# A change to a kernel

A Trainium2 kernel in Tile for eight cores. Each change is traced through the code before it is run; then its result is given, and at the end why.

## The inputs

From the reference program:

~~~python
D_MODEL = 1024
BATCH = 1
SEQ = 1024
DEPTH = 1
D_MIX = D_MODEL
D_CONV = D_MIX // 2
N_CONV_HEADS = 8
CONV_WIDTH = 31
D_POOL = D_MIX - D_CONV
POOL_WINDOWS = (2, 4, 8, 16)
N_POOL_GROUPS = len(POOL_WINDOWS)
POOL_GROUP_DIM = D_POOL // N_POOL_GROUPS
D_IN = 2 * D_CONV + D_POOL
D_FF = 2816
FFN_CONV_WIDTH = 3
EPS = 1e-6
kernel_name = "hybrid_conformer_pool_convffn_block"
_drawn_inputs = setup_float32
def setup_float32(seed: int = 0) -> dict:
    key = jax.random.key(0)
    ks = jax.random.split(key, 17)
    f32 = jnp.float32
    L = DEPTH
    def nrm(k, shape, scale):
        return jax.random.normal(k, shape, f32) * scale
    return {
        "x": jax.random.normal(ks[0], (BATCH, SEQ, D_MODEL), f32),
        "norm_mix_g": 1.0 + nrm(ks[1], (L, D_MODEL), 0.05),
        "w_in": nrm(ks[2], (L, D_MODEL, D_IN), D_MODEL ** -0.5),
        "conv_a_w": nrm(ks[3], (L, CONV_WIDTH, D_CONV), CONV_WIDTH ** -0.5),
        "conv_a_b": nrm(ks[4], (L, D_CONV), 0.02),
        "ln_a_g": 1.0 + nrm(ks[5], (L, D_CONV), 0.05),
        "ln_a_b": nrm(ks[6], (L, D_CONV), 0.02),
        "pool_w": nrm(ks[7], (L, N_POOL_GROUPS, POOL_GROUP_DIM, POOL_GROUP_DIM), POOL_GROUP_DIM ** -0.5),
        "pool_scale": 1.0 + nrm(ks[8], (L, D_POOL), 0.1),
        "w_out": nrm(ks[9], (L, D_MIX, D_MODEL), D_MIX ** -0.5),
        "norm_ffn_g": 1.0 + nrm(ks[10], (L, D_MODEL), 0.05),
        "w_up": nrm(ks[11], (L, D_MODEL, 2 * D_FF), D_MODEL ** -0.5),
        "conv_f_w": nrm(ks[12], (L, FFN_CONV_WIDTH, D_FF), FFN_CONV_WIDTH ** -0.5),
        "conv_f_b": nrm(ks[13], (L, D_FF), 0.02),
        "w_down": nrm(ks[14], (L, D_FF, D_MODEL), D_FF ** -0.5),
        "norm_final_g": 1.0 + nrm(ks[15], (D_MODEL,), 0.05),
    }
def setup_float32(seed=0):
    import zlib
    import numpy as np
    out = dict(_drawn_inputs(seed))
    spreads = {}
    factors = {'conv_a_b': 3.925, 'ln_a_b': 7.258, 'conv_f_b': 6.64}
    for name, (base, spread) in spreads.items():
        noise = np.random.default_rng([zlib.crc32(name.encode()), seed]).standard_normal(out[name].shape)
        drawn = base * np.exp(spread * noise) if base else spread * noise
        out[name] = __import__('jax').numpy.asarray(drawn.astype(out[name].dtype))
    for name, factor in factors.items():
        out[name] = (out[name] * factor).astype(out[name].dtype)
    return out
def setup_inputs():
    return {k: jnp.asarray(v).astype(jnp.bfloat16) for k, v in setup_float32(0).items()}
~~~

## The kernel

This version passes the check below. Parts that the changes do not touch are left out, as marked.

~~~python
import ml_dtypes
import numpy as np
from concourse import mybir, bass
from concourse.masks import make_identity
from concourse.replica_groups import get_cc_xor_peer_info
BF = mybir.dt.bfloat16
F32 = mybir.dt.float32
ACT = mybir.ActivationFunctionType
ALU = mybir.AluOpType
ET = mybir.EngineType
EPS = 1e-6
WINDOWS = (2, 4, 8, 16)
FFH = 1408
NT = 11
TABW = 2 * 288
# ... lines 16 to 25 left out
def _table():
    t = np.zeros((8, 128, TABW), np.float32)
    for r in range(8):
        first = r < 2
        for gs in range(2):
            w = WINDOWS[2 * (r % 2) + gs]
            base = 288 * gs
            for o in range(-2, 256):
# ... lines 34 to 36 left out
                for s in range(o - w + 1, o + 1):
# ... lines 38 to 43 left out
                    elif s < 128:
# ... lines 45 to 49 left out
def _masks():
    t = np.ones((8, 128, 2), np.float32)
    t[0:2, :, 0] = 0.0
    t[0, :, 1] = 0.0
    return t.reshape(8 * 128, 2)
def kernel(tc, ins, outs):
    nc = tc.nc
    PE = nc.tensor
    V = nc.vector
    A = nc.scalar
    G = nc.gpsimd
    SP = nc.sync
    tab_d = nc.inline_tensor(_table(), name="postab")
    msk_d = nc.inline_tensor(_masks(), name="posmask")
    with (
        tc.tile_pool(name="sb", bufs=1) as sb,
        tc.tile_pool(name="ps", bufs=1, space=bass.MemoryType.PSUM) as ps,
        tc.manual_schedule(engines={ET.PE, ET.DVE, ET.Activation, ET.Pool, ET.SP}),
    ):
        def bank(i, shape, dt=F32, name=None):
            return ps.tile(shape, dt, tag=f"b{i}", name=name or f"bk{i}")
        def peer(arm, x):
            p = get_cc_xor_peer_info(arm.logical, x, node_id_4=arm.node_id_4)
            return dict(pid=p.peer_pid, routing_id=p.peer_routing_id, dma_engine_mask=p.peer_dma_mask)
        def rows(nm):
            return ins[nm][0].rearrange("(k p) -> k p", p=128)
        def after(dma, inst):
            tc.add_manual_dep(dma.ins, inst.ins.name, mybir.DependencyInfo(mybir.DependencyClass.Sync, mybir.DependencyReason.DATA), reason="load pacing")
        def mm(out, lhsT, rhs, start, stop):
            return PE.matmul(out, lhsT, rhs, start=start, stop=stop, skip_group_check=True)
        def scaled(eng, out, in_, col):
            if eng is A:
                return A.activation(out, in_, ACT.Copy, scale=col)
            return eng.tensor_scalar(out=out, in0=in_, scalar1=col, scalar2=None, op0=ALU.mult)
        ident = sb.tile([128, 128], BF, name="ident")
        make_identity(nc, ident[:])
        vt0 = sb.tile([8, 128], BF, name="vt0")
        vt1 = sb.tile([64, 128], BF, name="vt1")
        vt2 = sb.tile([62, 128], BF, name="vt2")
        A.dma_start(out=vt0[:], in_=rows("norm_mix_g"))
        A.dma_start(out=vt2[:], in_=ins["conv_a_w"][0].rearrange("k (c p) -> (k c) p", p=128))
        A.preload_act_table_set("silu_and_others")
        small = [(0, "norm_ffn_g", 8), (8, "conv_a_b", 2), (10, "pool_scale", 2), (12, "ln_a_g", 4), (16, "ln_a_b", 4), (20, "conv_f_b", 11)]
        for r0, nm, n in small:
            G.dma_start(out=vt1[r0:r0 + n, :], in_=rows(nm))
        G.dma_start(out=vt1[31:64, :], in_=ins["conv_f_w"][0].rearrange("k (c p) -> (k c) p", p=128))
        pid = SP.partition_id()
        xp = sb.tile([128, 2, 1024], BF, name="xp")
        xh = sb.tile([32, 1024], BF, name="xh")
        SP.dma_start(out=xp[:, 0, :], in_=ins["x"][0, bass.ds((pid // 2) * 256, 128), :])
        SP.dma_start(out=xp[:, 1, :], in_=ins["x"][0, bass.ds((pid // 2) * 256 + 128, 128), :])
        SP.dma_start(out=xh[:], in_=ins["x"][0, bass.ds((((pid // 2) + 3) % 4) * 256 + 224, 32), :])
        xhq = sb.tile([128, 256], BF, name="xhq")
        SP.dma_start(out=xhq[:], in_=ins["x"][0, bass.ds((((pid // 2) + 3) % 4) * 256 + 224, 32), :].rearrange("t (q c) -> (t q) c", q=4))
        tabm = sb.tile([128, 2], F32, name="tabm")
        w_in = sb.tile([128, 8, 3, 256], BF, name="w_in", tag="wbig")
        wi = ins["w_in"][0].rearrange("(k p) n -> p k n", p=128)
        hs = pid % 2
        for j, c in ((0, 512), (1, 0), (2, 1024)):
            for k in (0, 4):
                SP.dma_start(out=w_in[:, k:k + 4, j, :], in_=wi[:, k:k + 4, bass.ds(hs * 256 + c, 256)])
            if j == 0:
                SP.dma_start(out=tabm[:], in_=msk_d[bass.ds(pid * 128, 128), :])
        tab = sb.tile([128, TABW], BF, name="tab")
        SP.dma_start(out=tab[:], in_=tab_d[bass.ds(pid * 128, 128), :])
        pw = sb.tile([128, 2, 128], BF, name="pw")
        SP.dma_start(out=pw[:], in_=ins["pool_w"][0].rearrange("g c d -> c g d"))
        xo = sb.tile([128, 1024], BF, name="xo")
        xo2 = sb.tile([2, 1024], BF, name="xo2")
        SP.dma_start(out=xo[:], in_=ins["x"][0, bass.ds(pid * 128, 128), :])
        SP.dma_start(out=xo2[:], in_=ins["x"][0, bass.ds(((pid + 7) % 8) * 128 + 126, 2), :])
        w_out = sb.tile([128, 8, 1024], BF, name="w_out", tag="wout")
        wo = ins["w_out"][0].rearrange("(k p) n -> p k n", p=128)
        SP.dma_start(out=w_out[:, 4:6, :], in_=wo[:, bass.ds(hs * 2 + 4, 2), :])
        SP.dma_start(out=w_out[:, 6:8, :], in_=wo[:, bass.ds(6 - hs * 2, 2), :])
        SP.dma_start(out=w_out[:, 0:2, :], in_=wo[:, bass.ds(hs * 2, 2), :])
        SP.dma_start(out=w_out[:, 2:4, :], in_=wo[:, bass.ds(2 - hs * 2, 2), :])
        half = pid // 4
        wu = ins["w_up"][0].rearrange("(k p) n -> p k n", p=128)
        wg = sb.tile([128, 8, FFH], BF, name="wg")
# ... lines 130 to 136 stand in the diff
                if only is None or q == only:
# ... lines 138 to 145 stand in the diff
        vp = V.partition_id()
        hv, hgv = vp % 2, vp // 4
        ha = A.partition_id() % 2
        o512 = sb.tile([128, 128], BF, name="o512")
        V.memset(o512[:], 1.0 / 512)
        o1024 = sb.tile([128, 1], BF, name="o1024")
        V.memset(o1024[:], 1.0 / 1024)
        onesf = sb.tile([128, 128], F32, name="onesf")
        V.memset(onesf[:], 1.0)
        mhalf = sb.tile([128, 3], F32, name="mhalf")
        V.memset(mhalf[:], -0.5)
# ... lines 157 to 164 stand in the diff
        T4 = sb.tile([128, 4, 32], F32, name="T4")
        E4 = sb.tile([128, 32], F32, name="E4")
        V.tensor_reduce(out=E4[:], in_=ident[:].rearrange("p (t q) -> p t q", q=4), axis=mybir.AxisListType.X, op=ALU.add)
        V.tensor_copy(T4[:], E4[:].unsqueeze(1).broadcast_to([128, 4, 32]))
        x1z = sb.tile([128, 8, 2, 128], BF, name="x1z")
        V.memset(x1z[:], 0.0)
        yr = sb.tile([128, 4, 130], BF, name="yr")
# ... lines 172 to 181 stand in the diff
                for _ in range(n):
                    PE.matmul(t[:], wz[:, 0:128], wz[:], start=True, stop=True)
            warm(7, 4, "warm0")
            gmp = bank(4, [128, 8], BF, "gmp")
            PE.transpose(gmp[:], vt0[:], ident[0:8, 0:8])
            warm(6, 1, "warm0b")
            gm = sb.tile([128, 8], F32, name="gm")
            V.tensor_copy(gm[:], gmp[:])
            wps = bank(3, [128, 4, 62], F32, "wps")
            for s in range(4):
                for j in range(4):
                    mm(wps[32 * s:32 * s + 32, j, :], vt2[:, 32 * j:32 * j + 32], ident[0:62, 0:62], j == 0, True)
            for s in range(4):
                q0 = 1 if s == 3 else 0
                k0 = 23 - 8 * s + q0
                A.activation(Wp[32 * s:32 * s + 32, :, :, q0:8].rearrange("p j c q -> p j q c"),
                             wps[32 * s:32 * s + 32, :, 2 * k0:2 * (k0 + 8 - q0)].rearrange("p j (q c) -> p j q c", c=2), ACT.Copy, scale=0.5)
            S = sb.tile([128, 4, 16, 32], BF, name="S")
            def build(j):
                G.tensor_tensor(
                    out=S[:, j, :, :], in0=eye4[:].unsqueeze(1).broadcast_to([128, 16, 32]),
                    in1=Wp[:, j, :, :].rearrange("p c q -> p (c q)").unsqueeze(2).broadcast_to([128, 16, 32]), op=ALU.mult)
            warm(7, 1, "warm1")
            pt = [bank(i, [128, 3, 288], BF, f"pt{i}") for i in range(3)]
            for c0, cn, src in ((32, 128, xp[:, 0, :]), (160, 128, xp[:, 1, :]), (0, 32, xh[:])):
                for k in range(8):
                    PE.transpose(pt[k // 3][:, k % 3, c0:c0 + cn], src[:, k * 128:k * 128 + 128], ident[0:cn, 0:cn])
            warm(7, 1, "warm2")
            junk = sb.tile([128, 1024], BF, name="junk")
            ss = sb.tile([128, 3], F32, name="ss")
            for b in range(2):
                A.activation(junk[:], xp[:, b, :], ACT.Square, scale=1.0 / 32, accum_out=ss[:, b:b + 1])
            ssq = sb.tile([128, 1], F32, name="ssq")
            A.activation(junk[:, 0:256], xhq[:], ACT.Square, scale=1.0 / 32, accum_out=ssq[:])
            build(0)
            build(1)
            ms = sb.tile([128, 3], F32, name="ms")
            rs = sb.tile([128, 3], F32, name="rs")
            hT = sb.tile([128, 8, 288], BF, name="hT")
            ig = [bank(4 + m, [128, 288], F32, f"ig{m}") for m in range(2)]
            iv = [bank(6 + m, [128, 288], F32, f"iv{m}") for m in range(2)]
            ssp = bank(3, [128, 1], F32, "ssp")
            for k in range(8):
                scaled(V, hT[:, k, :], pt[k // 3][:, k % 3, :], gm[:, k:k + 1])
                for m in range(2):
                    mm(ig[m][:], w_in[:, k, 0, m * 128:m * 128 + 128], hT[:, k, :], k == 0, k == 7)
                if k == 1:
                    mm(ssp[:], T4[:].rearrange("p q c -> p (q c)"), ssq[:], True, True)
                if k == 4:
                    V.tensor_scalar(out=ms[:, 0:2], in0=ss[:, 0:2], scalar1=EPS, scalar2=None, op0=ALU.add)
                    V.tensor_scalar(out=ms[:, 2:3], in0=ssp[:], scalar1=EPS, scalar2=None, op0=ALU.add)
                    G.tensor_tensor(out=rs[:], in0=ms[:], in1=mhalf[:], op=ALU.pow)
            build(2)
            build(3)
            hg = G.partition_id() // 4
            dgx = sb.tile([128, 288], F32, name="dgx")
            V.tensor_scalar(out=dgx[:, 32:160], in0=ident[:], scalar1=rs[:, 0:1], scalar2=None, op0=ALU.mult)
            V.tensor_scalar(out=dgx[:, 160:288], in0=ident[:], scalar1=rs[:, 1:2], scalar2=None, op0=ALU.mult)
            V.tensor_scalar(out=dgx[0:32, 0:32], in0=ident[0:32, 0:32], scalar1=rs[0:32, 2:3], scalar2=tabm[0:32, 0:1], op0=ALU.mult, op1=ALU.mult)
            def val(m):
                for k in range(8):
                    mm(iv[m][:], w_in[:, k, 1, m * 128:m * 128 + 128], hT[:, k, :], k == 0, k == 7)
            pvp = bank(2, [128, 64], BF, "pvp")
            PE.transpose(pvp[:], vt1[:], ident[0:64, 0:64])
            pv = sb.tile([128, 64], F32, name="pv")
            V.tensor_copy(pv[:], pvp[:])
            gf = pv[:, 0:8]
            cab, psc = pv[:, 8:10], pv[:, 10:12]
            cfb, cfw = pv[:, 20:31], pv[:, 31:64]
            gfb = sb.tile([128, 5, 130], BF, name="gfb")
            G.tensor_copy(gfb[:], gf[:, 3:8].unsqueeze(2).broadcast_to([128, 5, 130]))
            rb = bank(3, [128, 288], F32, "rb")
            mm(rb[:, 32:288], onesf[:], dgx[:, 32:288], True, False)
            mm(rb[:, 0:32], onesf[0:32, :], dgx[0:32, 0:32], False, True)
            rbs = sb.tile([128, 288], F32, name="rbs")
# ... lines 257 to 263 stand in the diff
                V.tensor_tensor(out=gn[:, m, :], in0=ig[m][:], in1=rbs[:], op=ALU.mult)
# ... lines 265 to 299 stand in the diff
                for q in range(8):
# ... lines 301 to 351 stand in the diff
                return yo[:, c, :] if c < 2 else yr[:, c - 2, :]
            def stats(cts, first):
                for b, c0 in ((0, 0), (1, 2)):
                    for i in range(2):
                        for c in cts:
                            t = yq[:, c, :] if i else yc(c)
                            mm(st[:, 2 * i + b:2 * i + b + 1], t[:, c0:c0 + 128], o512[:, 0:1], first, c == 3)
# ... lines 359 to 388 stand in the diff
                A.activation(ym[:, c, :], z[:, c, :], ACT.Silu, bias=lnb[:, c:c + 1], scale=lng[:, c:c + 1])
            for c in range(4):
                proj(c, ym[:, c, :], c == 3)
            x1b = sb.tile([128, 8, 130], BF, name="x1b")
            for m in range(3):
                scaled(A, h2[:, 0, m, :], pxs(m), gf[:, m:m + 1])
            V.tensor_tensor(out=h2[:, 0, 3:6, :], in0=px[1][:], in1=gfb[:, 0:3, :], op=ALU.mult)
            sent = V.tensor_tensor(out=h2[:, 0, 6:8, :], in0=px[2][:, 0:2, :], in1=gfb[:, 3:5, :], op=ALU.mult)
            load_up(4, 2, sent, only=1)
            for arm in tc.SwitchCoreId([ET.Pool], n=128):
                cc.remote_dma(h2[:, 1, :, :], h2[:, 0, :, :], remote_sem=cc.sems[2], **peer(arm, 4))
            cc.wait_inc(cc.sems[2], 8, acquire=[h2[:, 1, :, :]])
            sq = sb.tile([128, 8, 130], BF, name="sq")
            A.copy(x1b[:, 0:3, :], px[0][:])
            V.tensor_copy(x1b[:, 3:6, :], px[1][:])
            V.tensor_copy(x1b[:, 6:8, :], px[2][:, 0:2, :])
            A.activation(sq[:, 0:3, :], x1b[:, 0:3, :], ACT.Square)
            A.activation(sq[:, 3:8, :], x1b[:, 3:8, :], ACT.Square)
            aT = sb.tile([128, NT, 2, 128], BF, name="aT")
            pgs, pls = {}, {}
            def up(i, o):
                for k in range(8):
                    mm(pgs[i][:, o, :], wg[:, k, i * 128:i * 128 + 128], h2[:, o, k, :], k == 0 and o.start == 0, k == 7)
                for k in range(8):
                    mm(pls[i][:, o, :], wv[:, k, i * 128:i * 128 + 128], h2[:, o, k, 2:130], k == 0 and o.start == 0, k == 7)
            def up_banks(i):
                bg, bl = (0, 1) if i == 2 else (4 + (i + (i > 2)) % 2, 6 + (i + (i > 2)) % 2)
                pgs[i] = bank(bg, [128, 2, 130], F32, f"pg{i}")
                pls[i] = bank(bl, [128, 2, 128], F32, f"pl{i}")
            for i in range(3):
                up_banks(i)
            up(0, slice(0, 1))
            up(1, slice(0, 1))
            st2 = bank(3, [128, 2], F32, "st2")
            for m in range(8):
                for b, c0 in ((0, 0), (1, 2)):
                    mm(st2[:, b:b + 1], sq[:, m, c0:c0 + 128], o1024[:], m == 0 and b == 0, m == 7)
            v2 = sb.tile([128, 2], F32, name="v2")
            V.tensor_scalar(out=v2[:], in0=st2[:], scalar1=EPS, scalar2=None, op0=ALU.add)
            r2 = sb.tile([128, 2], F32, name="r2")
            G.tensor_tensor(out=r2[:], in0=v2[:], in1=mhalf[:, 0:2], op=ALU.pow)
            dg2 = sb.tile([128, 130], F32, name="dg2")
# ... lines 431 to 455 stand in the diff
                b, c, w = pieces[n]
                pd[n] = bank((0, 1, 2, 3, 4)[n], [128, w], F32, f"pd{n}")
                for m in range(w // 128):
                    mm(pd[n][:, m * 128:m * 128 + 128], x1z[:, c // 128 + m, b, :], ident[:], m == 0, False)
            T = {}
            def tiles(i):
                T[i] = dict(
                    gs=sb.tile([128, 2, 130], F32, name=f"gs_{i}", tag="gs", bufs=3),
                    t0=sb.tile([128, 2, 128], F32, name=f"t0_{i}", tag="t0", bufs=3),
                    t1=sb.tile([128, 2, 128], F32, name=f"t1_{i}", tag="t1", bufs=2),
                    sg=sb.tile([128, 2, 128], BF, name=f"sg_{i}", tag="sg", bufs=2),
                    vb=sb.tile([128, 2, 128], BF, name=f"vb_{i}", tag="vb", bufs=3))
            def value(i):
                A.copy(T[i]["vb"][:], pls[i][:])
            def gate(i):
                gs, t0 = T[i]["gs"], T[i]["t0"]
                V.tensor_tensor(out=gs[:], in0=pgs[i][:], in1=rbF[:], op=ALU.mult)
                scaled(A, t0[:], gs[:, :, 0:128], cfw[:, i:i + 1])
            def taps(i):
                gs, t0, t1, sg, vb = (T[i][n] for n in ("gs", "t0", "t1", "sg", "vb"))
                V.scalar_tensor_tensor(out=t1[:], in0=gs[:, :, 1:129], scalar=cfw[:, 11 + i:12 + i], in1=t0[:], op0=ALU.mult, op1=ALU.add)
                V.scalar_tensor_tensor(out=t1[:], in0=gs[:, :, 2:130], scalar=cfw[:, 22 + i:23 + i], in1=t1[:], op0=ALU.mult, op1=ALU.add)
                A.activation(sg[:], t1[:], ACT.Silu, bias=cfb[:, i:i + 1])
                last = i == NT - 1
                eng, h = (V, hgv) if last else (G, hg)
                for o, c in ((0, h * 64), (1, 64 - h * 64)):
                    src = pls[i][:, o, :] if last else vb[:, o, :]
                    eng.tensor_tensor(out=aT[:, i, :, bass.ds(c, 64)], in0=sg[:, o, :].rearrange("p (b t) -> p b t", b=2),
# ... lines 484 to 594 stand in the diff
~~~

## The check

Each version is built for the chip and then run in the instruction-level simulator with its race detector on. The run must end, and the outputs must be finite and agree with the reference within bounds. A version can fail by a data race, a semaphore race, a deadlock, NaN or inf, wrong values, a read of memory that it has not written, or a refusal by the build. The simulator fills memory that was never written with NaN and refuses most reads of bytes that still belong to an earlier tile. Tile gives a tile its slot at its first write; tiles of one tag take their slots in the order in which the code first writes them, while other ready work may be reordered; a deadlock over slots is found when the kernel is built.

## Change 1, to the kernel above

~~~diff
--- before.py
+++ after.py
@@ -130,7 +130,7 @@
         wv = sb.tile([128, 8, FFH], BF, name="wv")
         wd = sb.tile([128, NT, 1024], BF, name="wd", tag="wbig")
         wdd = ins["w_down"][0].rearrange("(k p) n -> p k n", p=128)
-        gfin = sb.tile([128, 1024], BF, name="gfin")
+        gfin = sb.tile([128, 512], BF, name="gfin")
         def load_up(c0, cn, inst=None, only=None):
             s, n = c0 * 128, cn * 128
             for q, (w, o) in enumerate(((wg, 0), (wv, 2816))):
@@ -138,8 +138,9 @@
                     d = SP.dma_start(out=w[:, :, s:s + n], in_=wu[:, :, bass.ds(half * FFH + (o + s), n)])
                     if inst is not None:
                         after(d, inst)
-        def load_down(c0, cn):
-            SP.dma_start(out=wd[:, c0:c0 + cn, :], in_=wdd[:, c0:c0 + cn, :])
+        def load_down(j, c0, cn):
+            col = (1 - half) * 512 if j == 0 else half * 512
+            SP.dma_start(out=wd[:, c0:c0 + cn, j * 512:j * 512 + 512], in_=wdd[:, c0:c0 + cn, bass.ds(col, 512)])
         load_up(0, 2, only=0)
         wz = sb.tile([128, 512], BF, name="wz")
         V.memset(wz[:], 0.0)
@@ -157,8 +158,6 @@
         Wp = sb.tile([128, 4, 2, 8], F32, name="Wp")
         V.memset(Wp[:], 0.0)
         R = sb.tile([128, 4, 2, 288], BF, name="R")
-        for s in range(1, 4):
-            V.memset(R[32 * s:32 * s + 32, :, :, 0:8 * s], 0.0)
         eye4 = sb.tile([128, 32], BF, name="eye4")
         for s in range(4):
             V.tensor_copy(eye4[32 * s:32 * s + 32, :], ident[32 * s:32 * s + 32, 32 * s:32 * s + 32])
@@ -172,10 +171,10 @@
         ysend = sb.tile([128, 4, 130], BF, name="ysend")
         h2 = sb.tile([128, 2, 8, 130], BF, name="h2")
         rbF = sb.tile([128, 2, 130], F32, name="rbF")
-        precv = sb.tile([128, 2, 1024], BF, name="precv")
-        every = sb.tile([128, 4, 2, 1024], BF, name="every")
-        psend = sb.tile([128, 2, 1024], BF, name="psend")
-        ob = sb.tile([128, 2, 1024], BF, name="ob")
+        precv = sb.tile([128, 2, 512], BF, name="precv")
+        psend = sb.tile([128, 2, 512], BF, name="psend")
+        every = sb.tile([128, 4, 2, 2, 257], F32, name="every")
+        snd = sb.tile([128, 2, 257], F32, name="snd")
         with tc.collective(replica_groups=[list(range(8))], shared_outs=[yr[:], h2[:], rbF[:], precv[:], every[:]], sems=11) as cc:
             def warm(b, n, name):
                 t = bank(b, [128, 512], F32, name)
@@ -257,7 +256,8 @@
             A.copy(rbs[:], rb[:])
             val(0)
             val(1)
-            hh = sb.tile([128, 2, 288], BF, name="hh")
+            hh = sb.tile([128, 2, 289], BF, name="hh")
+            V.memset(hh[:, :, 0:1], 0.0)
             gn = sb.tile([128, 2, 288], F32, name="gn")
             vr = sb.tile([128, 2, 288], F32, name="vr")
             for m in range(2):
@@ -265,35 +265,30 @@
                 A.activation(gn[:, m, :], gn[:, m, :], ACT.Tanh, scale=0.5)
             def glu(m):
                 V.tensor_tensor(out=vr[:, m, :], in0=iv[m][:], in1=rbs[:], op=ALU.mult)
-                V.scalar_tensor_tensor(out=hh[:, m, :], in0=gn[:, m, :], scalar=1.0, in1=vr[:, m, :], op0=ALU.add, op1=ALU.mult)
-            def spread(m, who):
-                for s in range(4):
-                    for j in range(4):
-                        o = R[32 * s:32 * s + 32, j, m, 8 * s:288]
-                        i = hh[32 * j:32 * j + 32, m, 0:288 - 8 * s]
-                        e = who[s * 4 + j]
-                        if e == "A":
-                            A.copy(o, i)
-                        else:
-                            (G if e == "G" else V).tensor_copy(o, i)
-            pn = [bank(0, [128, 256], F32, "pn0"), bank(1, [128, 256], F32, "pn1"), bank(4, [128, 256], F32, "pn2")]
+                V.scalar_tensor_tensor(out=hh[:, m, 1:289], in0=gn[:, m, :], scalar=1.0, in1=vr[:, m, :], op0=ALU.add, op1=ALU.mult)
+            def spread(m, banks):
+                for j in range(4):
+                    t = bank(banks[j], [128, 265], F32, f"sel{m}{j}")
+                    for s in range(4):
+                        mm(t[32 * s:32 * s + 32, :], ident[:, 32 * j:32 * j + 32], hh[:, m, 24 - 8 * s:289 - 8 * s], True, True)
+                    if j % 2:
+                        A.copy(R[:, j, m, 23:288], t[:])
+                    else:
+                        V.tensor_copy(R[:, j, m, 23:288], t[:])
+            pn = [bank(2, [128, 256], F32, "pn0"), bank(3, [128, 256], F32, "pn1"), bank(4, [128, 256], F32, "pn2")]
             xn = sb.tile([128, 3, 256], BF, name="xn")
-            glu(0)
-            spread(0, "VAVGVAVVVAVGVAVG")
-            glu(1)
-            for b in range(2):
+            def pnorm(b):
                 for k in range(8):
                     mm(pn[b][:], hT[:, k, 32 + 128 * b:160 + 128 * b], w_in[:, k, 2, :], k == 0, k == 7)
-            for kk in range(2):
-                for j in range(4):
-                    mm(pn[2][32 * j:32 * j + 32, :], hT[:, 4 * kk + j, 0:32], w_in[:, 4 * kk + j, 2, :], kk == 0, kk == 1)
+            glu(0)
+            glu(1)
+            spread(0, (0, 1, 2, 3))
+            pnorm(0)
             scaled(A, xn[:, 0, :], pn[0][:], rs[:, 0:1])
-            spread(1, "VAVGVAVVVGVGVVVG")
-            scaled(A, xn[:, 1, :], pn[1][:], rs[:, 1:2])
-            scaled(A, xn[:, 2, :], pn[2][:], rs[:, 2:3])
-            pc = [bank(6 + i, [128, 258], F32, f"pc{i}") for i in range(2)]
-            pb = [bank(2 + i, [128, 258], F32, f"pb{i}") for i in range(2)]
-            pm = [bank(4 + i, [128, 258], F32, f"pm{i}") for i in range(2)]
+            spread(1, (4, 5, 0, 1))
+            pc = [bank(7 - i, [128, 258], F32, f"pc{i}") for i in range(2)]
+            pb = [bank(i, [128, 258], F32, f"pb{i}") for i in range(2)]
+            pm = [bank(5 - i, [128, 258], F32, f"pm{i}") for i in range(2)]
             dT = sb.tile([128, 2, 258], BF, name="dT")
             yo = sb.tile([128, 4, 130], BF, name="yo")
             def conv(ct):
@@ -301,51 +296,27 @@
                     for j in range(4):
                         mm(pc[ct][32 * j:32 * j + 32, :], S[:, j, ct * 8 + q, :], R[:, j, ct, 23 + q:281 + q], q == 0, q == 7)
             conv(0)
-            for g in range(2):
-                b0 = 288 * g
-                gc = slice(g * 128, g * 128 + 128)
-                mm(pb[g][:, 0:17], xn[:, 2, gc], tab[:, b0:b0 + 17], True, False)
-                mm(pb[g][:, 2:145], xn[:, 0, gc], tab[:, b0 + 17:b0 + 160], False, False)
-                mm(pb[g][:, 130:258], xn[:, 1, gc], tab[:, b0 + 160:b0 + 288], False, True)
+            conv(1)
             V.tensor_scalar(out=ysend[:, 0, :], in0=pc[0][:, bass.ds(128 - hv * 128, 130)], scalar1=cab[:, 0:1], scalar2=None, op0=ALU.add)
-            A.copy(dT[:, 0, :], pb[0][:])
-            V.tensor_copy(dT[:, 1, :], pb[1][:])
-            conv(1)
-            for g in range(2):
-                mm(pm[g][:], pw[:, g, :], dT[:, g, :], True, True)
             A.activation(ysend[:, 1, :], pc[1][:, bass.ds(128 - ha * 128, 130)], ACT.Identity, bias=cab[:, 1:2])
             for arm in tc.SwitchCoreId([ET.Pool], n=128):
                 cc.remote_dma(yr[:, 0:2, :], ysend[:, 0:2, :], remote_sem=cc.sems[0], **peer(arm, 1))
             cc.wait_inc(cc.sems[0], 16, acquire=[yr[:, 0:2, :]])
-            scaled(V, ysend[:, 2, :], pm[0][:, bass.ds(128 - hv * 128, 130)], psc[:, 0:1])
-            scaled(A, ysend[:, 3, :], pm[1][:, bass.ds(128 - ha * 128, 130)], psc[:, 1:2])
-            for arm in tc.SwitchCoreId([ET.Pool], n=128):
-                cc.remote_dma(yr[:, 2:4, :], ysend[:, 2:4, :], remote_sem=cc.sems[1], **peer(arm, 1))
-            cc.wait_inc(cc.sems[1], 16, acquire=[yr[:, 2:4, :]])
             V.tensor_scalar(out=yo[:, 0, :], in0=pc[0][:, bass.ds(hv * 128, 130)], scalar1=cab[:, 0:1], scalar2=None, op0=ALU.add)
             A.activation(yo[:, 1, :], pc[1][:, bass.ds(ha * 128, 130)], ACT.Identity, bias=cab[:, 1:2])
-            scaled(V, yo[:, 2, :], pm[0][:, bass.ds(hv * 128, 130)], psc[:, 0:1])
-            scaled(A, yo[:, 3, :], pm[1][:, bass.ds(ha * 128, 130)], psc[:, 1:2])
             yq = sb.tile([128, 4, 130], BF, name="yq")
-            own = A.activation(yq[:, 0:2, :], yo[:, 0:2, :], ACT.Square)
-            load_up(0, 2, own, only=1)
-            load_up(2, 2)
-            load_up(4, 2, only=0)
+            A.activation(yq[:, 0:2, :], yo[:, 0:2, :], ACT.Square)
+            pnorm(1)
+            for kk in range(2):
+                for j in range(4):
+                    mm(pn[2][32 * j:32 * j + 32, :], hT[:, 4 * kk + j, 0:32], w_in[:, 4 * kk + j, 2, :], kk == 0, kk == 1)
+            scaled(V, xn[:, 1, :], pn[1][:], rs[:, 1:2])
+            scaled(A, xn[:, 2, :], pn[2][:], rs[:, 2:3])
             lng = sb.tile([128, 4], F32, name="lng")
             lnb = sb.tile([128, 4], F32, name="lnb")
             for t, c in ((lng, 12), (lnb, 16)):
                 V.tensor_copy(t[:, 0:2], pv[:, bass.ds(hv * 2 + c, 2)])
                 V.tensor_copy(t[:, 2:4], pv[:, bass.ds(c + 2 - hv * 2, 2)])
-            px = [bank(i, [128, 3, 130], F32, f"px{i}") for i in range(3)]
-            def pxs(m):
-                return px[m // 3][:, m % 3, :]
-            for m in range(8):
-                mm(pxs(m)[:, 2:130], xo[:, m * 128:m * 128 + 128], ident[:], m % 3 == 0, False)
-            for m in range(8):
-                mm(pxs(m)[:, 0:2], xo2[:, m * 128:m * 128 + 128], ident[0:2, 0:2], False, False)
-            def proj(k, src, stop=False):
-                for m in range(8):
-                    mm(pxs(m), w_out[:, k, m * 128:m * 128 + 128], src, False, stop)
             st = bank(3, [128, 4], F32, "st")
             mb = bank(7, [128, 130], F32, "mb")
             def yc(c):
@@ -359,30 +330,59 @@
                             first = False
                 for c in cts:
                     mm(mb[:], o512[:], yc(c), c == 0, c == 3)
-            proj(4, yo[:, 2, :])
             stats((0, 1), True)
+            for g in range(2):
+                b0 = 288 * g
+                gc = slice(g * 128, g * 128 + 128)
+                mm(pb[g][:, 0:17], xn[:, 2, gc], tab[:, b0:b0 + 17], True, False)
+                mm(pb[g][:, 2:145], xn[:, 0, gc], tab[:, b0 + 17:b0 + 160], False, False)
+                mm(pb[g][:, 130:258], xn[:, 1, gc], tab[:, b0 + 160:b0 + 288], False, True)
             A.activation(yq[:, 2:4, :], yr[:, 0:2, :], ACT.Square)
+            V.tensor_copy(dT[:, 0, :], pb[0][:])
+            V.tensor_copy(dT[:, 1, :], pb[1][:])
             stats((2, 3), False)
             mu2 = sb.tile([128, 2], F32, name="mu2")
             A.activation(mu2[:], st[:, 0:2], ACT.Square)
+            for g in range(2):
+                mm(pm[g][:], pw[:, g, :], dT[:, g, :], True, True)
             mbs = sb.tile([128, 130], F32, name="mbs")
             A.copy(mbs[:], mb[:])
             ve = sb.tile([128, 2], F32, name="ve")
             V.scalar_tensor_tensor(out=ve[:], in0=st[:, 2:4], scalar=EPS, in1=mu2[:], op0=ALU.add, op1=ALU.subtract)
             rl = sb.tile([128, 2], F32, name="rl")
             G.tensor_tensor(out=rl[:], in0=ve[:], in1=mhalf[:, 0:2], op=ALU.pow)
+            for g in range(2):
+                scaled(A, ysend[:, 2 + g, :], pm[g][:, bass.ds(128 - ha * 128, 130)], psc[:, g:g + 1])
+            for arm in tc.SwitchCoreId([ET.Pool], n=128):
+                cc.remote_dma(yr[:, 2:4, :], ysend[:, 2:4, :], remote_sem=cc.sems[1], **peer(arm, 1))
+            cc.wait_inc(cc.sems[1], 16, acquire=[yr[:, 2:4, :]])
+            own = scaled(A, yo[:, 2, :], pm[0][:, bass.ds(ha * 128, 130)], psc[:, 0:1])
+            load_up(0, 2, own, only=1)
+            load_up(2, 2)
+            load_up(4, 2, only=0)
+            scaled(A, yo[:, 3, :], pm[1][:, bass.ds(ha * 128, 130)], psc[:, 1:2])
             z = sb.tile([128, 4, 130], F32, name="z")
             for c in range(4):
                 V.tensor_tensor(out=z[:, c, :], in0=yc(c), in1=mbs[:], op=ALU.subtract)
-            proj(5, yo[:, 3, :])
-            proj(6, yr[:, 2, :])
-            proj(7, yr[:, 3, :])
             dg = sb.tile([128, 130], F32, name="dg")
             V.tensor_scalar(out=dg[:, 2:130], in0=ident[:], scalar1=rl[:, 1:2], scalar2=None, op0=ALU.mult)
             V.tensor_scalar(out=dg[:, 0:2], in0=ident[:, 0:2], scalar1=rl[:, 0:1], scalar2=None, op0=ALU.mult)
-            lb = bank(4, [128, 130], F32, "lb")
+            px = [bank(i, [128, 3, 130], F32, f"px{i}") for i in range(3)]
+            def pxs(m):
+                return px[m // 3][:, m % 3, :]
+            for m in range(8):
+                mm(pxs(m)[:, 2:130], xo[:, m * 128:m * 128 + 128], ident[:], m % 3 == 0, False)
+            for m in range(8):
+                mm(pxs(m)[:, 0:2], xo2[:, m * 128:m * 128 + 128], ident[0:2, 0:2], False, False)
+            def proj(k, src, stop=False):
+                for m in range(8):
+                    mm(pxs(m), w_out[:, k, m * 128:m * 128 + 128], src, False, stop)
+            proj(4, yo[:, 2, :])
+            proj(5, yo[:, 3, :])
+            lb = bank(6, [128, 130], F32, "lb")
             mm(lb[:], onesf[:], dg[:], True, True)
-            warm(6, 3, "warm3")
+            proj(6, yr[:, 2, :])
+            proj(7, yr[:, 3, :])
             ym = sb.tile([128, 4, 130], BF, name="ym")
             for c in range(4):
                 V.tensor_tensor(out=z[:, c, :], in0=z[:, c, :], in1=lb[:], op=ALU.mult)
@@ -431,25 +431,30 @@
             V.tensor_scalar(out=dg2[:, 2:130], in0=ident[:], scalar1=r2[:, 1:2], scalar2=None, op0=ALU.mult)
             V.tensor_scalar(out=dg2[:, 0:2], in0=ident[:, 0:2], scalar1=r2[:, 0:1], scalar2=tabm[:, 1:2], op0=ALU.mult, op1=ALU.mult)
             up(2, slice(0, 1))
+            up(0, slice(1, 2))
             rb2 = bank(3, [128, 130], F32, "rb2")
             mm(rb2[:], onesf[:], dg2[:], True, True)
             scaled_ = A.copy(rbF[:, 0, :], rb2[:])
             load_up(6, 2, scaled_)
             load_up(8, 3)
-            load_down(0, 4)
-            load_down(4, 4)
-            load_down(8, 3)
-            SP.dma_start(out=gfin[:], in_=ins["norm_final_g"][:].partition_broadcast(128))
+            load_down(0, 0, 6)
+            load_down(0, 6, 5)
+            load_down(1, 0, 6)
+            load_down(1, 6, 5)
+            SP.dma_start(out=gfin[:], in_=ins["norm_final_g"][bass.ds(half * 512, 512)].partition_broadcast(128))
             for arm in tc.SwitchCoreId([ET.Pool], n=128):
                 cc.remote_dma(rbF[:, 1, :], rbF[:, 0, :], remote_sem=cc.sems[3], **peer(arm, 4))
             cc.wait_inc(cc.sems[3], 8, acquire=[rbF[:, 1, :]])
             riv = sb.tile([128, 128], F32, name="riv")
             V.reciprocal(riv[:], rbF[:, 0, 2:130])
-            for b in range(2):
-                G.tensor_tensor(out=x1z[:, :, b, bass.ds(hg * 64, 64)], in0=x1b[:, :, 2 + 64 * b:66 + 64 * b],
-                                in1=riv[:, 64 * b:64 * b + 64].unsqueeze(1).broadcast_to([128, 8, 64]), op=ALU.mult)
+            for j, m0 in ((0, 4 - hg * 4), (1, hg * 4)):
+                for b in range(2):
+                    G.tensor_tensor(out=x1z[:, 4 * j:4 * j + 4, b, bass.ds(hg * 64, 64)], in0=x1b[:, bass.ds(m0, 4), 2 + 64 * b:66 + 64 * b],
+                                    in1=riv[:, 64 * b:64 * b + 64].unsqueeze(1).broadcast_to([128, 4, 64]), op=ALU.mult)
             rc = sb.tile([1, 2, 128], F32, name="rc")
             rts = sb.tile([128, 2], F32, name="rts")
+            for o, c in ((0, hg * 64), (1, 64 - hg * 64)):
+                G.tensor_copy(rc[:, :, bass.ds(c, 64)], rbF[0:1, o, 2:130].rearrange("p (b t) -> p b t", b=2))
             pieces = [(0, 0, 512), (0, 512, 512), (1, 0, 512), (1, 512, 256), (1, 768, 256)]
             pd = {}
             def residual(n):
@@ -484,111 +489,105 @@
                                       in1=src.rearrange("p (b t) -> p b t", b=2), op=ALU.mult)
             for i in range(3):
                 tiles(i)
+            value(0)
+            for i in (1, 2):
                 up(i, slice(1, 2))
-                value(i)
-            for i in range(3):
-                gate(i)
-            for o, c in ((0, hg * 64), (1, 64 - hg * 64)):
-                G.tensor_copy(rc[:, :, bass.ds(c, 64)], rbF[0:1, o, 2:130].rearrange("p (b t) -> p b t", b=2))
-            for i in range(3):
-                taps(i)
+            value(1)
+            gate(0)
+            gate(1)
+            taps(0)
+            value(2)
+            gate(2)
+            taps(1)
+            taps(2)
             rt = bank(3, [128, 2], F32, "rt")
             for i in range(3, NT):
                 tiles(i)
                 up_banks(i)
                 up(i, slice(0, 2))
-                if i == 4:
+                if i == 5:
                     for b in range(2):
                         mm(rt[:, b:b + 1], rc[:, b, :], onesf[0:1, 0:1], b == 0, b == 1)
-                    A.copy(rts[:], rt[:])
-                if i == 5:
                     residual(0)
                     residual(1)
                     residual(2)
+                if i == 6:
                     residual(3)
+                if i == NT - 1:
+                    taps(i - 1)
                 gate(i)
                 if i < NT - 1:
                     value(i)
-                taps(i)
-            ov = outs[0][0].rearrange("(h r b t) d -> b r h t d", h=2, r=4, b=2)
-            ff = sb.tile([128, 4, 1024], F32, name="ff", tag="wout")
-            fin = [ff[:, b, :] for b in range(2)]
-            fg = [ff[:, 2 + b, :] for b in range(2)]
-            fs = sb.tile([128, 5], F32, name="fs")
-            fv = [sb.tile([128, 1], F32, name=f"fv{b}") for b in range(2)]
-            fr = [sb.tile([128, 1], F32, name=f"fr{b}") for b in range(2)]
+                if i == 5:
+                    A.copy(rts[:], rt[:])
+                if 3 < i < NT - 1:
+                    taps(i - 1)
+            taps(NT - 1)
+            A.preload_act_table_set("sqrt_and_others")
+            ov = outs[0][0].rearrange("(h r b t) (c d) -> b r h t c d", h=2, r=4, b=2, c=2)
+            fin = sb.tile([128, 2, 512], F32, name="fin")
+            fs = sb.tile([128, 3], F32, name="fs")
             def down(n, ks=range(NT)):
                 b, c, w = pieces[n]
                 if n == 4:
                     residual(n)
                 for k in ks:
                     mm(pd[n][:], aT[:, k, b, :], wd[:, k, c:c + w], False, k == NT - 1)
-            def send(n, eng):
+            def exchange(n):
+                b = pieces[n][0]
+                scaled(A, psend[:, b, :], pd[n][:], rts[:, b:b + 1])
+                for arm in tc.SwitchCoreId([ET.Pool], n=128):
+                    cc.remote_dma(precv[:, b, :], psend[:, b, :], remote_sem=cc.sems[4 + b], **peer(arm, 4))
+                cc.wait_inc(cc.sems[4 + b], 8, acquire=[precv[:, b, :]])
+            def vals(ap, c0=0, c1=512):
+                return ap[..., c0 // 2:c1 // 2].bitcast(BF)
+            def sums(ap):
+                return ap[..., 256:257]
+            def total(n, q):
                 b, c, w = pieces[n]
-                if eng is A:
-                    scaled(A, psend[:, b, c:c + w], pd[n][:], rts[:, b:b + 1])
-                else:
-                    scaled(V, psend[:, b, c:c + w], pd[n][:], rts[:, b:b + 1])
+                cs = slice(c - 512, c - 512 + w)
+                V.scalar_tensor_tensor(out=fin[:, b, cs], in0=pd[n][:], scalar=rts[:, b:b + 1], in1=precv[:, b, cs], op0=ALU.mult, op1=ALU.add)
+                A.activation(junk[:, cs], fin[:, b, cs], ACT.Square, scale=1.0 / 32, accum_out=fs[:, q:q + 1])
+                V.tensor_tensor(out=vals(snd[:, b, :], c - 512, c - 512 + w), in0=fin[:, b, cs], in1=gfin[:, cs], op=ALU.mult)
+            def gather(b, sem, c0, c1):
                 for arm in tc.SwitchCoreId([ET.Pool], n=128):
-                    cc.remote_dma(precv[:, b, c:c + w], psend[:, b, c:c + w], remote_sem=cc.sems[4 + n], **peer(arm, 4))
-                cc.wait_inc(cc.sems[4 + n], 8, acquire=[precv[:, b, c:c + w]])
-            def add(n):
-                b, c, w = pieces[n]
-                cs = slice(c, c + w)
-                V.scalar_tensor_tensor(out=fin[b][:, cs], in0=pd[n][:], scalar=rts[:, b:b + 1], in1=precv[:, b, cs], op0=ALU.mult, op1=ALU.add)
-            def square(n):
-                b, c, w = pieces[n]
-                cs = slice(c, c + w)
-                A.activation(junk[:, cs], fin[b][:, cs], ACT.Square, scale=1.0 / 32, accum_out=fs[:, n:n + 1])
-            def weigh(n):
-                b, c, w = pieces[n]
-                cs = slice(c, c + w)
-                V.tensor_tensor(out=fg[b][:, cs], in0=fin[b][:, cs], in1=gfin[:, cs], op=ALU.mult)
-            def scale(b):
-                A.activation(ob[:, b, 0:448], fg[b][:, 0:448], ACT.Copy, scale=fr[b][:])
-                V.tensor_scalar(out=ob[:, b, 448:1024], in0=fg[b][:, 448:1024], scalar1=fr[b][:], scalar2=None, op0=ALU.mult)
-            def gather(b):
-                for arm in tc.SwitchCoreId([ET.Pool, ET.SP], n=128):
                     r = arm.logical % 8
-                    if r in (1, 2, 3):
-                        cc.remote_dma(every[:, r, b, :], ob[:, b, :], remote_sem=cc.sems[9 + b], **peer(arm, r))
-                    elif r == 0:
-                        SP.dma_start(out=ov[b, 0], in_=ob[:, b, :])
-                        cc.wait_inc(cc.sems[9 + b], 48, acquire=[every[:, :, b, :]])
-                        for q in range(1, 4):
-                            SP.dma_start(out=ov[b, q], in_=every[:, q, b, :])
+                    if r:
+                        cc.remote_dma(every[:, r % 4, b, r // 4, c0:c1], snd[:, b, c0:c1], remote_sem=cc.sems[sem], **peer(arm, r))
+            def finish(b, waits):
+                q = sb.tile([128, 4, 1], F32, name=f"q{b}")
+                f = sb.tile([128, 4, 1], F32, name=f"f{b}")
+                for arm in tc.SwitchCoreId([ET.Pool, ET.SP, ET.DVE, ET.Activation], n=128):
+                    if arm.logical % 8 == 0:
+                        for sem, c0, c1 in waits:
+                            cc.wait_inc(cc.sems[sem], 80, acquire=[every[:, 1:4, b, 0, c0:c1], every[:, :, b, 1, c0:c1]])
+                        V.scalar_tensor_tensor(out=q[:, 0, :], in0=sums(snd[:, b, :]), scalar=EPS, in1=sums(every[:, 0, b, 1, :]), op0=ALU.add, op1=ALU.add)
+                        V.scalar_tensor_tensor(out=q[:, 1:4, :], in0=sums(every[:, 1:4, b, 0, :]), scalar=EPS, in1=sums(every[:, 1:4, b, 1, :]), op0=ALU.add, op1=ALU.add)
+                        A.activation(q[:], q[:], ACT.Sqrt)
+                        V.reciprocal(f[:], q[:])
+                        for r in range(4):
+                            if r == 0:
+                                V.tensor_scalar(out=vals(every[:, 0, b, 0, :]), in0=vals(snd[:, b, :]), scalar1=f[:, 0, :], scalar2=None, op0=ALU.mult)
+                                V.tensor_scalar(out=vals(every[:, 0, b, 1, :]), in0=vals(every[:, 0, b, 1, :]), scalar1=f[:, 0, :], scalar2=None, op0=ALU.mult)
+                            else:
+                                V.tensor_scalar(out=vals(every[:, r, b, :, :]), in0=vals(every[:, r, b, :, :]), scalar1=f[:, r, :], scalar2=None, op0=ALU.mult)
+                            SP.dma_start(out=ov[b, r], in_=vals(every[:, r, b, :, :]))
             down(0, range(NT - 1))
+            down(1, range(NT - 1))
             down(0, range(NT - 1, NT))
-            send(0, A)
-            down(1)
-            send(1, A)
-            add(0)
-            square(0)
-            weigh(0)
-            add(1)
-            square(1)
-            weigh(1)
-            V.scalar_tensor_tensor(out=fv[0][:], in0=fs[:, 0:1], scalar=EPS, in1=fs[:, 1:2], op0=ALU.add, op1=ALU.add)
+            exchange(0)
+            down(1, range(NT - 1, NT))
+            total(1, 0)
+            V.tensor_copy(sums(snd[:, 0, :]), fs[:, 0:1])
+            gather(0, 6, 0, 257)
             down(2)
-            send(2, A)
-            G.tensor_tensor(out=fr[0][:], in0=fv[0][:], in1=mhalf[:, 0:1], op=ALU.pow)
-            scale(0)
+            exchange(2)
             down(3)
-            send(3, A)
-            gather(0)
+            finish(0, [(6, 0, 257)])
+            total(3, 1)
+            gather(1, 7, 0, 128)
             down(4)
-            send(4, A)
-            add(2)
-            square(2)
-            weigh(2)
-            add(3)
-            square(3)
-            weigh(3)
-            V.scalar_tensor_tensor(out=fs[:, 2:3], in0=fs[:, 2:3], scalar=EPS, in1=fs[:, 3:4], op0=ALU.add, op1=ALU.add)
-            add(4)
-            square(4)
-            weigh(4)
-            V.tensor_tensor(out=fv[1][:], in0=fs[:, 2:3], in1=fs[:, 4:5], op=ALU.add)
-            G.tensor_tensor(out=fr[1][:], in0=fv[1][:], in1=mhalf[:, 0:1], op=ALU.pow)
-            scale(1)
-            gather(1)
+            total(4, 2)
+            V.tensor_tensor(out=sums(snd[:, 1, :]), in0=fs[:, 1:2], in1=fs[:, 2:3], op=ALU.add)
+            gather(1, 8, 128, 257)
+            finish(1, [(7, 0, 128), (8, 128, 257)])
~~~

### Trace

1. Hunks in order.
- `gfin` shrinks to 512 columns.
- `load_down(j, c0, cn)` loads `wd` (tag `wbig`) by column half.
- The `R` memsets go.
- `precv` and `psend` halve. `every` becomes F32 [128,4,2,2,257], `snd` is new, `ob` goes.
- `hh` gains a zero column.
- `spread` moves to PE through banks 0-3, then 4, 5, 0, 1.
- `pn` takes banks 2, 3, 4; `pc` 7, 6; `pb` 0, 1; `pm` 5, 4; `lb` 6.
- The pool branch, `px` and `proj` move later. `warm3` goes.
- `up(0, slice(1,2))` and the `rc` copies move earlier. `x1z` is filled by halves.
- `taps` runs one trip behind `gate`.
- `fin` leaves tag `wout`. The tail uses `cc.sems[4..8]` and finishes on core 0.

2. Does `R` still hold the old values without the memsets? Old: `R[32s+.., j, m, col]` = old hh[col-8s], zero below. New: hh[i+1] holds old hh[i], and `t[32s.., n]` = hh[24-8s+n], copied to column 23+n, which gives old hh[23-8s+n].
- s=0, n=0: column 23 = old hh[23].
- s=2, n=0: hh[8] = old hh[7], and 23-16 = 7.
- s=3, n=0: hh[0], zero by `V.memset(hh[:, :, 0:1], 0.0)`; the old column 23 lay in the zeroed 0:24.
- s=0 end: hh[288] = old hh[287] at column 287.

`conv` reads `23 + q:281 + q`, q 0..7, so columns 23..287. Columns 0..22 are never read. The lhsT `ident[:, 32j:32j+32]` selects channels 32j.. into partitions 32s... Each write has `start=True` on its own quadrant, and 265 F32 is 1060 bytes, inside one bank. All of `hh[:, m, :]` is written by the memset and `glu(m)`.

3. Do the banks make a cycle, given that program order holds per engine?
- Bank 0: pt0, sel00, sel12, pb0, px0, pg2, pd0.
- Bank 1: pt1, sel01, sel13, pb1, px1, pl2, pd1.
- Bank 2: pt2, pvp, sel02, pn0, px2, pd2.
- Bank 3: wps, ssp, rb, sel03, pn1, st, st2, rb2, rt, pd3.
- Bank 4: gmp, ig0, sel10, pn2, pm1, pg0, ..., pd4.
- Bank 5: ig1, sel11, pm0, pg1, ..., pg10.
- Bank 6: warm0b, iv0, pc1, lb, pl0, ..., pl9. Bank 7: warm0, warm1, warm2, iv1, pc0, mb, pl1, ..., pl10.

Each successor's first write follows, in code order, the predecessor's last read. sel12 needs only the V copy of sel00. `pnorm(1)` needs A's copy of sel03. mb needs both pc0 reads, printed before `stats((0, 1), True)`. `pn[2]` is named before sel10 but written after it, and slots go by first write. No wait points backwards.

4. PE now meets remote waits sooner: `stats((2, 3), False)` before the `pm` matmuls, and `up(0, slice(1, 2))` before `rb2`. Could two cores wait on each other? The peer's `ysend[:, 0:2, :]` comes from `conv`, and its `h2[:, 0]` from `px`; both are sent before those PE points. Each send precedes the wait, so the cycle never forms.

5. Accumulation of `up(0, slice(1,2))`: start is `k == 0 and o.start == 0`, false. The o=0 half cleared the bank's bits at its first matmul, so the o=1 columns overwrite at k=0, then add. The Trainium skill's PSUM page gives this for disjoint columns. `px` uses the same pattern with `m % 3 == 0`, unchanged.

6. The shifted `taps`. Before the loop: taps 0, 1, 2. Trip 3 does none. Trip 4 does taps(3), trip 9 taps(8), trip 10 taps(9) ahead of `gate(10)`, then `taps(10)`. All eleven run. gs has 3 slots: `gate(4)` needs gs_1, freed by taps(1); gate(10) needs gs_7, freed by taps(7). t1 and sg have two slots and are first written inside `taps`. `up(5)` takes banks 4 and 6, used by i=3 before (i=4 takes 5 and 7): its pg3 was read by gate(3), its pl3 by value(3). `rts` is copied at trip 5 and `residual(3)` reuses bank 3 at trip 6.

7. Do the column halves agree? `load_down` j=0 has `(1 - half) * 512`, j=1 `half * 512`. `x1z` j=0 has m0 = 4-4·hg, j=1 has 4·hg. On half 0 that is columns 512.. with blocks 4-7, then 0.. with blocks 0-3; on half 1 the reverse. Pieces 0 and 2 (c=0) go to the xor-4 peer, which owns exactly that half; pieces 1, 3 and 4 stay. `gfin` takes `half * 512`. Each fill covers only the core's own 64 tokens and the peer adds the rest.

8. The tail. `snd` row: 256 F32 words = 512 BF values, word 256 the sum. total(1) writes words 0..255 and `tensor_copy` word 256; gather(0) sends 0:257. total(3) has cs 0:256, words 0..127, sent as 0:128. total(4) fills 128..255, the sum follows, sent as 128:257. Every sent word is written first. Squares carry 1/1024, the halves add up, EPS is added once, then sqrt and reciprocal: the right norm.

9. Semaphore counts. Formerly three senders r=1,2,3 met 48, so 16 each, and a xor-4 send meets 8. Now 48 + 8 from r=4 leaves 24 of 80 for r=5,6,7, that is 8 each. This fits if these xor peers carry an 8-engine mask as x=4 does; `peer_dma_mask` is not printed. Semaphores 4 to 8 each serve one wait, so no other increment can meet it.

10. `every` on core 0: r=1..3 land in [r,·,0], r=4 in [0,·,1], r=5..7 in [r-4,·,1]. Slot [0,b,0] is local only and V fills it from `snd`. The acquire covers `1:4, b, 0` and `:, b, 1`, all remote slots. Word 256 of [0,b,0] is neither written nor read. b=1 arrivals are disjoint from finish(0). Partition h*64+t with `ov[b, r]` gives row h·512+r·128+b·64+t, and c is the sender's half.

11. Can core 0 stall the others inside `finish(0)`? Before it, core 0 has sent exchange(0) and exchange(2), all that core 4 needs from it. The other cores skip the body. No hang follows.

12. Legality and space. G touches only SBUF. The scalar `f[:, r, :]` is F32 [128,1]. The in-place scaling has identical input and output patterns. Sqrt's set is loaded after the last Silu. Space: every +64, snd +2056, ob -4096, precv and psend -4096, gfin -1024, fin +4096, near -3000 bytes. The output DMA pairs [2,64,2,512] with [128,2,512]; the earlier one split partitions likewise, and the Trainium skill does not say what the builder's dimension limit is.

13. Weighing: no printed line yields a fault. The riskiest access is core 0's read of `every`, closed by `cc.wait_inc(cc.sems[sem], 80, acquire=...)` provided the 8-increment inference of step 9 holds. The output DMA's extra dimension is the lesser doubt. The forecast is a pass.

Verdict before the run: it passes the check (chance of passing: 77 in 100).

### Result

The version passed the check.

## Why change 1 passed

A near version read memory that it had not written, or went out of bounds:

~~~text
concourse.bass_interp.WorkerFailure: Worker process crashed during simulation: 1 (exit code 1), 2 (exit code 1), 3 (exit code 1), 4 (exit code 1), 5 (exit code 1), 6 (exit code 1), 7 (exit code 1), 8 (exit code 1)
Worker 1 raised RuntimeError: Attempt to read data for sbuf tensor R_172 (id: 30) accessed memory that's partially uninitialized
(The other workers' errors are in this exception's `raised`, and on stderr.)
~~~

From that version to this one (the hunks that bear on the fault; 6 others are left out):

~~~diff
--- before.py
+++ after.py
@@ -159,6 +159,4 @@
         V.memset(Wp[:], 0.0)
         R = sb.tile([128, 4, 2, 288], BF, name="R")
-        for s in range(1, 4):
-            V.memset(R[32 * s:32 * s + 32, :, :, 0:8 * s], 0.0)
         eye4 = sb.tile([128, 32], BF, name="eye4")
         for s in range(4):
@@ -259,5 +257,6 @@
             val(0)
             val(1)
-            hh = sb.tile([128, 2, 288], BF, name="hh")
+            hh = sb.tile([128, 2, 289], BF, name="hh")
+            V.memset(hh[:, :, 0:1], 0.0)
             gn = sb.tile([128, 2, 288], F32, name="gn")
             vr = sb.tile([128, 2, 288], F32, name="vr")
@@ -267,14 +266,14 @@
             def glu(m):
                 V.tensor_tensor(out=vr[:, m, :], in0=iv[m][:], in1=rbs[:], op=ALU.mult)
-                V.scalar_tensor_tensor(out=hh[:, m, :], in0=gn[:, m, :], scalar=1.0, in1=vr[:, m, :], op0=ALU.add, op1=ALU.mult)
+                V.scalar_tensor_tensor(out=hh[:, m, 1:289], in0=gn[:, m, :], scalar=1.0, in1=vr[:, m, :], op0=ALU.add, op1=ALU.mult)
             def spread(m, banks):
                 for j in range(4):
-                    t = bank(banks[j], [128, 264], F32, f"sel{m}{j}")
+                    t = bank(banks[j], [128, 265], F32, f"sel{m}{j}")
                     for s in range(4):
-                        mm(t[32 * s:32 * s + 32, :], ident[:, 32 * j:32 * j + 32], hh[:, m, 24 - 8 * s:288 - 8 * s], True, True)
+                        mm(t[32 * s:32 * s + 32, :], ident[:, 32 * j:32 * j + 32], hh[:, m, 24 - 8 * s:289 - 8 * s], True, True)
                     if j % 2:
-                        A.copy(R[:, j, m, 24:288], t[:])
+                        A.copy(R[:, j, m, 23:288], t[:])
                     else:
-                        V.tensor_copy(R[:, j, m, 24:288], t[:])
+                        V.tensor_copy(R[:, j, m, 23:288], t[:])
             pn = [bank(2, [128, 256], F32, "pn0"), bank(3, [128, 256], F32, "pn1"), bank(4, [128, 256], F32, "pn2")]
             xn = sb.tile([128, 3, 256], BF, name="xn")
~~~

The weakest place is column 23 of `R`. `conv` reads `R[:, j, ct, 23 + q:281 + q]`, so at q = 0 it needs column 23 in all four partition groups. Now `R[:, j, m, 23:288]` receives all 265 columns of `t`, and `hh[:, m, 24 - 8 * s:289 - 8 * s]` supplies them: column 23 gets old hh[23], hh[15], hh[7] for s = 0, 1, 2 and the memset zero for s = 3. Columns 0 to 22 are never read, so the removed memsets are not missed.

The near version copied only `R[:, j, m, 24:288]`. Its memsets covered `0:8 * s`, that is 0:8, 0:16 and 0:24 for s = 1, 2, 3. Column 23 was thus written only in partitions 96 to 127. The message, a read of `R_172` that is "partially uninitialized", fits this: likely `conv`'s q = 0 matmul, as the message names no instruction. The kernel before the change had the same memsets, but its `spread` wrote `R[32 * s:32 * s + 32, j, m, 8 * s:288]`, which covered column 23 for s = 0, 1, 2.

The deciding rule, that a read must find written bytes, comes from the checker's message; the missing column is plain from the code.

The trace in hindsight. Step 2 decided it: it named the columns `conv` reads, 23 to 287, and followed column 23 back to a written element of `hh` for s = 0, 2 and 3; s = 1 rests on its general formula, which gives old hh[15]. Step 9 rested on an inference, 8 increments for each of r = 5 to 7 as for r = 4, since `peer_dma_mask` is not printed; the pass supports 48 + 8 + 24 = 80. Step 12 left the dimension limit of the output DMA open, and the build accepted it. Behaviour on a chip was not run.

To carry over. When a copy into a staging tile is narrowed or its zero fill is removed, compute the lowest and highest column that the consumer reads, here 23 and 287, and check for each partition group that some write covers both.
